# A change to a kernel

A Trainium2 kernel in raw Bass. Each change is traced through the code before it is run; then its result is given, and at the end why.

## The inputs

From the reference program:

~~~python
D_MODEL = 2048
BATCH = 1
SEQ = 256
DEPTH = 1
F32 = jnp.float32
CHUNK = 64
N_META = 16
N_MIXERS = 3
CONV_WIDTH = 31
MLA_HEADS = D_MODEL // 128
MLA_Q_LORA = D_MODEL // 4
MLA_KV_LORA = D_MODEL // 8
MLA_NOPE = 128
MLA_ROPE = 64
MLA_V = 128
ROPE_THETA = 10000.0
Q_BLOCK = 128
HGRN_HEAD_DIM = 128
HGRN_HEADS = D_MODEL // HGRN_HEAD_DIM
HGRN_BLOCK = 16
N_EXPERTS = 32
N_GROUPS = 4
EXPERTS_PER_GROUP = N_EXPERTS // N_GROUPS
TOP_K = 2
EXPERT_FF = D_MODEL // 4
MOE_BLOCK = 256
DEEPNORM_ALPHA = (2 * DEPTH) ** 0.25
DEEPNORM_BETA = (8 * DEPTH) ** -0.25
N_CONV_LAYERS = len(range(0, DEPTH, N_MIXERS))
N_MLA_LAYERS = len(range(1, DEPTH, N_MIXERS))
N_HGRN_LAYERS = len(range(2, DEPTH, N_MIXERS))
LN_EPS = 1e-5
RMS_EPS = 1e-6
kernel_name = 'hybrid_chunk_causal_conv_mla_hgrn2_moe'
~~~

The reference program's inputs, by name, type and shape:

~~~text
x: float32 [1, 256, 2048]
meta_tokens: float32 [16, 2048]
ln_mix_g: float32 [1, 2048]
ln_mix_b: float32 [1, 2048]
ln_ffn_g: float32 [1, 2048]
ln_ffn_b: float32 [1, 2048]
conv_pw1_w: float32 [1, 2048, 4096]
conv_pw1_b: float32 [1, 4096]
conv_dw_w: float32 [1, 31, 2048]
conv_dw_b: float32 [1, 2048]
conv_ln_g: float32 [1, 2048]
conv_ln_b: float32 [1, 2048]
conv_pw2_w: float32 [1, 2048, 2048]
conv_pw2_b: float32 [1, 2048]
mla_wdq: float32 [0, 2048, 512]
mla_q_norm_g: float32 [0, 512]
mla_wuq: float32 [0, 512, 3072]
mla_wdkv: float32 [0, 2048, 320]
mla_kv_norm_g: float32 [0, 256]
mla_wukv: float32 [0, 256, 4096]
mla_wo: float32 [0, 2048, 2048]
hgrn_w_in: float32 [0, 2048, 8192]
hgrn_lb_logits: float32 [1, 2048]
hgrn_norm_g: float32 [0, 128]
hgrn_wo: float32 [0, 2048, 2048]
router_w: float32 [2048, 32]
router_b: float32 [32]
moe_w_gate: float32 [1, 32, 2048, 512]
moe_w_up: float32 [1, 32, 2048, 512]
moe_w_down: float32 [1, 32, 512, 2048]
~~~

## The kernel

This version passes the check below. Parts that the changes do not touch are left out, as marked.

~~~python
import concourse.bass as bass
from concourse import mybir
from concourse.bass import ds
from contextlib import ExitStack
D = 2048
SEQ = 256
META = 16
LEN = META + SEQ
TAPS = 31
E = 32
GROUPS = 4
PER = E // GROUPS
FF = 512
P = 128
KT = D // P
TT = SEQ // P
SLOTS = 64
BLOCKS = SEQ // SLOTS
ALPHA = 2.0 ** 0.25
LN_EPS = 1e-5
PAD = TAPS - 1 - META
PAR = 5 + TAPS
RING = 12
RAW = 4
PARTS = 4
W1_CHUNKS = 2 * KT
W_CHUNKS = W1_CHUNKS + KT
QUAD = 4
QUADS = E // QUAD
# ... lines 30 to 32 left out
BEGUN = 2
SUMMED = 4
# ... lines 35 to 40 stand in the diff
SHIFT_TILES = KT - 2
SHIFTED = ((0, 4), (4, 8), (8, 12), (12, 14))
SQUARED = ((0, 4), (4, 8), (14, 15), (8, 12), (12, 14), (15, 16))
NORMED = ((0, 1), (1, 2), (2, 4), (4, 8), (8, 12), (12, 16))
def build(nc, xT_in, x_in, par_in, w1, w2, b2, ln1_g, ln1_b, ln2_g, ln2_b, rw_in, rb_in, wg, wu, wd, out):
    f32, bf16, u32, i32 = mybir.dt.float32, mybir.dt.bfloat16, mybir.dt.uint32, mybir.dt.int32
    f32r = mybir.dt.float32r
    ALU, ACT, AX = mybir.AluOpType, mybir.ActivationFunctionType, mybir.AxisListType
    ctx = ExitStack()
    with ctx:
        def sb(name, shape, dt=f32):
            return ctx.enter_context(nc.sbuf_tensor(name, shape, dt))
        def sem(name):
            return ctx.enter_context(nc.semaphore(name))
# ... lines 55 to 66 left out
        hT = xT[:, :, 0:SEQ]
        s_lo = under("s_lo", [P, KT, SEQ])
        conv = sb("conv", [P, KT, SEQ])
        x_hi = under("x_hi", [P, KT, LEN])
# ... lines 71 to 78 stand in the diff
        terms_r = under("terms_r", [P, TERMS, SEQ])
        terms = sb("terms", [P, TERMS, SEQ])
# ... lines 81 to 83 left out
        ones = sb("ones", [P, P])
        mean_w = sb("mean_w", [P, P])
        ident = sb("ident", [P, P])
# ... lines 87 to 90 left out
        before = sb("before", [P, P], bf16)
        ones_b = sb("ones_b", [P, P], bf16)
        rw = sb("rw", [P, KT * E])
        logit_parts = glu_sig[:, 0, 0:SEQ]
        norm_tmp = glu_sig[:, 1, 0:TT]
        rb = sb("rb", [P, E])
        stats = sb("stats", [P, TT, 4, 6])
        mv = sb("mv", [P, TT, 2])
        rstd = sb("rstd", [P, TT])
# ... lines 100 to 114 stand in the diff
        picked = sb("picked", [P, E])
        routed = sb("routed", [P, TT, E], bf16)
        rank = sb("rank", [P, TT, E])
        weight = sb("weight", [P, TT, E])
# ... lines 119 to 123 left out
        slot_no = sb("slot_no", [P, BLOCKS, SLOTS])
        pick = sb("pick", [P, TT, QUAD, SLOTS], f32r)
# ... lines 126 to 137 stand in the diff
        wd_end = wd.rearrange("e (f p) n -> e p f n", p=P)
        ps = ctx.enter_context(nc.psum_tensor("ps", [P, 8, 512], f32))
        def running(j):
            bank = 7 - j % 2
# ... lines 142 to 151 stand in the diff
        arrived_odd = sem("arrived_odd")
        first_used = sem("first_used")
        freed = [sem(f"freed{s}") for s in range(RING)]
        xT_in_s = [sem("xT_lo"), sem("xT_hi")]
        par_s, x_s, b2_s, gain_s, bias_s, rw_s, rb_s = (
            sem(n) for n in ("par_in", "x_in", "b2_in", "gain_in", "bias_in", "rw_in", "rb_in"))
# ... lines 158 to 162 left out
        w_used = sem("w_used")
        primed = sem("primed")
# ... lines 165 to 174 left out
        shift_ps, shifted = sem("shift_ps"), sem("shifted")
        centred = sem("centred")
        squared = sem("squared")
        var_in = sem("var_in")
# ... lines 179 to 181 left out
        pool_steps = sem("pool_steps")
        scaled = sem("scaled")
# ... lines 184 to 193 stand in the diff
        logit_sum = sem("logit_sum")
        scores_s = sem("scores")
# ... lines 196 to 199 left out
        weighted = sem("weighted")
# ... lines 201 to 203 left out
        x_sb = sem("x_sb")
# ... lines 205 to 215 left out
        total_0 = sem("total_0")
# ... lines 217 to 220 left out
        def wait(eng, s, value):
            if isinstance(value, int) and value <= 0:
                return
            eng.wait_ge(s, value)
# ... lines 225 to 277 left out
        def _(sp):
# ... lines 279 to 289 left out
            def pw2_chunk(k):
                n = W1_CHUNKS + k
                low_made(sp, n - RAW)
                sp.dma_start(ring[:, raw_slot(n), :], w2[k * P:(k + 1) * P, :]).then_inc(arrived[raw_slot(n)], 16)
# ... lines 294 to 299 stand in the diff
            for part in range(2):
                sp.dma_start(b2_rows[part:part + 1, :].bitcast(f32).rearrange("o (p k) -> o p k", k=KT),
                             b2_parts[:, part, :].bitcast(f32)).then_inc(b2_rows_s, 16)
            for k in range(RAW):
# ... lines 304 to 317 stand in the diff
                        for c in (2 * a, 2 * a + 1):
# ... lines 319 to 325 left out
                    src = w_v[ds(e, 1), a, :, :].rearrange("o p n -> (o p) n")
                    if (kind, a) == ("gate", 0) and in_advance(n):
                        continue
                    if (kind, a) == ("gate", 0) and not n_is_first(n):
                        odd = q % 2
                        sp.wait_ge(first_used, n)
# ... lines 332 to 335 left out
                    if in_halves(n) and kind != "down":
                        for half in range(2):
                            if (a, half) == (0, 1):
                                sp.wait_ge(first_used, n + 1)
# ... lines 340 to 382 left out
        def _(pool):
# ... lines 384 to 429 left out
            def shift_tiles(a, b):
                pool.wait_ge(kept, b)
                pool.wait_ge(shifted, 1)
                part = conv[:, a:b, :]
                nc.gpsimd.tensor_tensor(part, part, shift.rearrange("p (o t) -> p o t", o=1)
                                        .broadcast_to([P, b - a, SEQ]), ALU.subtract).then_inc(centred, 1)
            def inverse_root(count, dst, var):
                pool.wait_ge(var_ready, count)
                nc.gpsimd.tensor_tensor(dst, var, minus_half[:, 0:dst.shape[1]], ALU.pow).then_inc(root_made, 1)
# ... lines 439 to 449 left out
            for n in range(W1_CHUNKS + 2, W_CHUNKS):
# ... lines 451 to 462 stand in the diff
                cols = slice(c * 512, (c + 1) * 512)
                pool.wait_ge(scaled_r, c + 1)
                nc.gpsimd.tensor_tensor(result[:, 1, cols], result[:, 1, cols], bias[:, cols], ALU.add
                                        ).then_inc(out_pool, 1)
        @block.scalar
        def _(act):
            def preload(func):
                act.preload_act_table(func)
            def high(n, c):
                act.wait_ge(arrived[raw_slot(c)], 16 * (n - c) // RAW + 16 * (c // RAW) + 16)
                wait(act, w_used, n - PARTS + 1)
# ... lines 474 to 476 left out
            for half in range(2):
                high(half, half)
                act.wait_ge(xT_in_s[half], 16)
# ... lines 480 to 484 left out
            def gates_of(i):
                for j in range(4):
                    tile = 4 * i + j
                    last = isinstance(tile, int) and tile == KT - 1
                    at = tile * PAR
# ... lines 490 to 535 left out
            for c, (a, b) in enumerate(SQUARED):
# ... lines 537 to 540 left out
                nc.scalar.activation(squares[:, a:b, :], conv[:, a:b, :], ACT.Square).then_inc(squared, 1)
# ... lines 542 to 544 left out
            act.wait_ge(var_in, 1)
            nc.scalar.activation(rstd_c, var_c, ACT.Sqrt).then_inc(root, 1)
            preload(ACT.Silu)
            for k in range(KT):
# ... lines 549 to 551 left out
                nc.scalar.activation(conv[:, k, :], conv[:, k, :], ACT.Silu,
                                     scale=par[:, k * PAR + 3:k * PAR + 4],
# ... lines 554 to 580 stand in the diff
                    chunk_used(act, UP_END, n + 1)
                    wait(act, mid_done, n)
                    nc.scalar.activation(act_sb, ps_gu[:, q % 2 * 256:q % 2 * 256 + 256], ACT.Silu).then_inc(act_done, 1)
                    if q == QUAD - 1 and ends:
                        break
                    if q == QUAD - 1:
                        copy_x(i + 1)
                    chunk_used(act, DOWN_END, n + 1)
                    wait(act, add_ps, 8 * (2 * i + q // 2))
# ... lines 590 to 595 stand in the diff
            late = load_late(act)
# ... lines 597 to 624 left out
        def _(dve):
            n_step, n_root = [0], [0]
            def done(ins):
                n_step[0] += 1
                ins.then_inc(step, 1)
                dve.wait_ge(step, n_step[0])
# ... lines 631 to 662 left out
            def conv_tile(tile):
# ... lines 664 to 680 left out
                nc.vector.tensor_tensor(rest, sums_ab[0], rest, ALU.add).then_inc(taps, 1)
                dve.wait_ge(taps, count + DVE_TAPS + 1)
                if tile == KT - 1:
                    nc.vector.tensor_tensor(conv[:, tile, :], sums_ab[1], rest, ALU.add).then_inc(taps, 1)
                    return
                nc.vector.tensor_tensor(sums_ab[1], sums_ab[1], rest, ALU.add).then_inc(taps, 1)
                dve.wait_ge(taps, count + DVE_TAPS + 2)
                if tile >= SHIFT_TILES:
                    dve.wait_ge(shifted, 1)
                    nc.vector.tensor_tensor(conv[:, tile, :], sums_ab[1], shift, ALU.subtract).then_inc(taps, 1)
                elif tile == 0:
                    nc.vector.tensor_copy(total_c, sums_ab[1]).then_inc(taps, 1)
                else:
                    nc.vector.tensor_tensor(total_c, sums_ab[1], total_c, ALU.add).then_inc(taps, 1)
            make_u(0)
            for tile in range(KT):
                conv_tile(tile)
                if tile == 4:
# ... lines 699 to 704 stand in the diff
                a, b = NORMED[c]
                dve.wait_ge(centred, 4)
                part = conv[:, a:b, :]
                done(nc.vector.tensor_tensor(part, part, over_tiles(mean_sb, a, b), ALU.subtract))
            def scale_tiles(c):
                a, b = NORMED[c]
                part = conv[:, a:b, :]
                nc.vector.tensor_tensor(part, part, over_tiles(rstd_c, a, b), ALU.mult).then_inc(scaled, 1)
            def split_tiles(c):
                a, b = NORMED[c]
                dve.wait_ge(silu_c, b)
                nc.vector.tensor_copy(s_hi[:, a:b, :], conv[:, a:b, :]).then_inc(s_hi_s, 1)
                dve.wait_ge(s_hi_s, c + 1)
                nc.vector.tensor_tensor(s_lo[:, a:b, :], conv[:, a:b, :], s_hi[:, a:b, :].bitcast(f32),
                                        ALU.subtract).then_inc(s_lo_s, 1)
            dve.wait_ge(sums, 1)
            done(nc.vector.tensor_copy(mean_sb, ps_mean))
            done(nc.vector.tensor_tensor(newton, ps_mean, mean_sb, ALU.mult))
# ... lines 723 to 728 stand in the diff
            done(nc.vector.reciprocal(rstd_c, rstd_c))
# ... lines 730 to 733 left out
            for c in range(2, len(NORMED)):
                centre_tiles(c)
# ... lines 736 to 807 stand in the diff
                    sel[:, t, :].rearrange("p (g e) -> p g e", g=GROUPS),
                    gmark[:, t, :].rearrange("p (g o) -> p g o", o=1).broadcast_to([P, GROUPS, PER]), ALU.add)
            done(ins)
# ... lines 811 to 831 stand in the diff
                    pick[:, :, :, :],
                    slot_no[:, ds(block_of(QUAD * i), 1), :].rearrange("p (o i) s -> p o i s", o=1)
# ... lines 834 to 840 stand in the diff
                ins = nc.vector.tensor_scalar(more[:, b:b + 1], most[:, :], float(b * SLOTS), float(QUADS),
                                              ALU.is_gt, ALU.mult)
            done(ins)
            done(nc.vector.reduce_sum(quads_f[:, 0:1], more[:, :], AX.X))
            done(nc.vector.tensor_scalar(quads_f[:, 1:2], quads_f[:, 0:1], -1.0, None, ALU.add))
            done(nc.vector.tensor_scalar(quads_f[:, 2:3], quads_f[:, 0:1], 16.0, -24.0, ALU.mult, ALU.add))
# ... lines 847 to 852 stand in the diff
                                                   scale=1.0, scalar=0.0, op0=ALU.mult, op1=ALU.add,
                                                   accum_out=gates[:, k, t:t + 1]).then_inc(step, 1)
                    n_step[0] += 1
                    dve.wait_ge(step, n_step[0])
            done(nc.vector.tensor_tensor(gsum[:, :], gates[:, 0, :], gates[:, 1, :], ALU.add))
            done(nc.vector.reciprocal(gsum[:, :], gsum[:, :]))
            for k in range(2):
                ins = nc.vector.tensor_tensor(gates[:, k, :], gates[:, k, :], gsum[:, :], ALU.mult)
# ... lines 861 to 866 left out
            def add_rows(adds, banks):
                for k in banks:
                    dve.wait_ge(add_ps, adds + k + 1)
                    part = h[:, k // 4, k % 4 * 512:(k % 4 + 1) * 512]
                    nc.vector.tensor_tensor(part, part, ps_add[:, k % 2, :], ALU.add).then_inc(added, 1)
            def quad(i, ends=False, adds=None):
# ... lines 873 to 875 left out
                wait(dve, pT_ps, 2 * i)
                nc.vector.tensor_tensor(
                    pick_w[:, :, :, :], pick[:, :, :, :].bitcast(f32),
                    weight[:, :, ds(expert_of(QUAD * i), QUAD)].rearrange("p t (i o) -> p t i o", o=1)
                    .broadcast_to([P, TT, QUAD, SLOTS]), ALU.mult).then_inc(weighted, 1)
# ... lines 881 to 890 stand in the diff
                    combines = q % 2 == 0 and not (q == 0 and isinstance(i, int))
                    dve.wait_ge(act_done, n + 1)
                    wait(dve, midT_ps, n)
                    up = 256 - q % 2 * 256
                    nc.vector.tensor_tensor(mid, act_sb, ps_gu[:, up:up + 256], ALU.mult).then_inc(mid_done, 1)
# ... lines 896 to 902 left out
                    if q % 2 == 1:
                        dve.wait_ge(pT_ps, pair + 1)
                        wait(dve, add_ps, 8 * pair)
                        nc.vector.tensor_copy(pickT[:, :, :], ps_pT.rearrange("p (t c) -> p t c", t=TT)
# ... lines 907 to 912 stand in the diff
                                          ps_y[SLOTS:P, :, :].rearrange("p b n -> p (b n)")).then_inc(y_sb[1], 1)
# ... lines 914 to 932 left out
            def end_add(c):
                cols = slice(c * 512, (c + 1) * 512)
# ... lines 935 to 983 left out
        def _(pe):
# ... lines 985 to 1026 left out
            def squares_part(c):
                pe.wait_ge(squared, c + 1)
                for k in range(*SQUARED[c]):
                    mm = nc.tensor.matmul(ps_var, mean_w[:, :], squares[:, k, :], start=(k == 0),
# ... lines 1031 to 1039 left out
            nc.tensor.matmul(ps_shift, mean_w[:, :], total_c, start=True, stop=True).then_inc(shift_ps, 1)
            pe.wait_ge(b2_rows_s, 32)
# ... lines 1042 to 1047 stand in the diff
            for bank in range(2):
                prime_x(bank)
            pe.wait_ge(shifted, 1)
# ... lines 1051 to 1055 left out
            squares_part(5).then_inc(sums, 1)
            prime_x(3)
# ... lines 1058 to 1064 stand in the diff
            mm.then_inc(primed, 1)
            def pw2_part(t, k):
# ... lines 1067 to 1070 left out
                for at, (part, nb) in enumerate(order):
# ... lines 1072 to 1076 left out
                    mm = nc.tensor.matmul(ps[:, 4 * t + nb, :], s_part[:, k, t * P:(t + 1) * P],
                                          ring_r[:, slot, nb * 512:(nb + 1) * 512],
                                          start=False, stop=(k == KT - 1 and part == 2))
                    if k == KT - 1 and part == 2 and at < len(order) - (1 if t == 1 else 0):
                        mm.then_inc(pw2, 1)
                return mm
            for step_k in range(KT + PW2_LEAD):
# ... lines 1084 to 1088 left out
                if step_k >= PW2_LEAD:
                    k = step_k - PW2_LEAD
# ... lines 1091 to 1119 stand in the diff
            nc.tensor.matmul(ps[:, 2, E:2 * E], before[:, :], routed[:, 1, :], start=False, stop=True)
            nc.tensor.matmul(ps[:, 3, 0:E], ones_b[:, :], routed[:, 0, :], start=True, stop=False)
            nc.tensor.matmul(ps[:, 3, 0:E], ones_b[:, :], routed[:, 1, :], start=False, stop=True
                             ).then_inc(ranks_ps, 1)
            def gather(i, banks):
                pe.wait_ge(picked_s, i + 1)
                for b in banks:
                    wait(pe, x_sb, 8 * i + b - 1)
                    for kk in range(2):
                        for at, (part, t) in enumerate(((h_hi, 0), (h_hi, 1), (h_lo, 0), (h_lo, 1))):
                            mm = nc.tensor.matmul(ps_x[:, b % 2, kk * 256:(kk + 1) * 256],
                                                  part[:, t, 2 * b + kk, :],
# ... lines 1132 to 1137 stand in the diff
                pe.wait_ge(y_sb[0], rows)
                pe.wait_ge(y_sb[1], rows)
                pe.wait_ge(pT_sb, pairs)
                for k in banks:
                    t, cb = k // 4, k % 4
                    wait(pe, added, adds + max(k - 1, 0))
# ... lines 1144 to 1149 left out
            def end_down(c, n):
# ... lines 1151 to 1158 left out
                for f in range(4):
                    for g in range(2):
                        mm = nc.tensor.matmul(ps_y[g * SLOTS:(g + 1) * SLOTS, c % 2, 0:256],
# ... lines 1162 to 1173 left out
            def quad(i, ends=False, adds=None):
                if adds is None:
                    adds = 16 * i - 8 if not ends else last_adds
                for q in range(QUAD):
# ... lines 1178 to 1184 left out
                    for m in range(4):
# ... lines 1186 to 1201 left out
                        if q == 0:
                            pe.wait_ge(x_sb, 8 * i + 2 * m + 2)
                        for c in range(4):
                            for hh in range(2):
                                mm = nc.tensor.matmul(
# ... lines 1207 to 1210 left out
                        if m == 1:
                            mm.then_inc(first_used, 1)
# ... lines 1213 to 1219 stand in the diff
                        pe.wait_ge(weighted, i + 1)
                        wait(pe, pT_sb, pair)
                        for t in range(TT):
                            mm = nc.tensor.transpose(ps_pT[:, t * P:(t + 1) * P],
                                                     pick_w[:, t, q - 1:q + 1, :].rearrange("p i s -> p (i s)"),
                                                     ident[:, :])
                        mm.then_inc(pT_ps, 1)
# ... lines 1227 to 1229 left out
                    wait(pe, midT_sb, n)
                    for c in range(2):
                        src = mid[:, c * P:(c + 1) * P] if ends and q == QUAD - 1 else mid[:, c::2]
                        mm = nc.tensor.transpose(ps_mid[:, c * P:(c + 1) * P], src, ident[:, :])
                    mm.then_inc(midT_ps, 1)
# ... lines 1235 to 1247 left out
                    wait(pe, y_sb[0], n)
                    wait(pe, y_sb[1], n)
                    for f in range(4):
                        s = 8 + f
                        landed(8 + f // 2 * 2, n)
                        for nb in range(2):
                            for g in range(2):
                                mm = nc.tensor.matmul(ps_y[g * SLOTS:(g + 1) * SLOTS, nb, :],
                                                      midT[:, f % 2, (f // 2) * SLOTS:(f // 2 + 1) * SLOTS],
                                                      ring[:, s, g * 1024 + nb * 512:g * 1024 + (nb + 1) * 512],
# ... lines 1258 to 1266 stand in the diff
            late = load_late(pe)
            late_adds = load_late_adds(pe)
# ... lines 1269 to 1278 left out
def kernel(**inputs):
# ... lines 1280 to 1289 left out
    rw = inp["router_w"].reshape(KT, P, E).transpose(1, 0, 2).reshape(P, KT * E)
# ... lines 1291 to 1304 left out
~~~

## The check

Each version is built for the chip and then run in the instruction-level simulator with its race detector on. The run must end, and the outputs must be finite and agree with the reference within bounds. A version can fail by a data race, a semaphore race, a deadlock, NaN or inf, wrong values, a read of memory that it has not written, or a refusal by the build. The simulator fills memory that was never written with NaN and refuses most reads of bytes that still belong to an earlier tile.

## Change 1, to the kernel above

~~~diff
--- before.py
+++ after.py
@@ -35,6 +35,7 @@
 DVE_TAPS = TAPS - BEGUN - SUMMED
 AHEAD = 8
 WARM = 22
+AFTER_LOGITS = 12
 TERMS = 17
 PAIR_OF = (0, 1, 2, 1)
 TILE_OPS = DVE_TAPS + 3
@@ -71,8 +72,12 @@
         h = sb("h", [P, TT, D])
         gain_bias_r = under("gain_bias_r", [P, 2, D])
         b2_rows = gain_bias_r[0:2, 1, :]
-        gain_bias = sb("gain_bias", [P, 2, D])
-        gain, bias = gain_bias[:, 0, :], gain_bias[:, 1, :]
+        h_lo_all = sb("h_lo_all", [P, 2, D])
+        gain, bias = (conv[:, 8 * a:8 * a + 8, :].rearrange("p k t -> p (k t)") for a in range(2))
+        gain_cols, bias_cols = sb("gain_cols", [P, KT]), sb("bias_cols", [P, KT])
+        gain_k, bias_k = sb("gain_k", [P, KT]), sb("bias_k", [P, KT])
+        row_sums = sb("row_sums", [P, 2, E])
+        offset = sb("offset", [P, TT, E])
         par = sb("par", [P, KT * PAR])
         glu_sig = sb("glu_sig", [P, 2, LEN])
         u = sb("u", [P, 2, PAD + LEN])
@@ -100,15 +105,11 @@
         score = sb("score", [P, TT, E])
         sel = sb("sel", [P, TT, E])
         top8 = sb("top8", [P, TT, GROUPS, 8])
-        gscore = sb("gscore", [P, TT, GROUPS])
         gbest = sb("gbest", [P, TT])
-        gmark = sb("gmark", [P, TT, GROUPS])
-        gfirst = sb("gfirst", [P, TT])
         grank = sb("grank", [P, GROUPS])
         sel_in = sb("sel_in", [P, TT, E])
         best = sb("best", [P, TT, 8])
         best_at = sb("best_at", [P, TT, 8], u32)
-        best_f = sb("best_f", [P, TT, 2])
         hot = sb("hot", [P, 2, TT, E])
         gates = sb("gates", [P, 2, TT])
         gsum = sb("gsum", [P, TT])
@@ -126,12 +127,13 @@
         pick_w = sb("pick_w", [P, TT, QUAD, SLOTS])
         pickT = sb("pickT", [P, TT, P])
         h_hi = terms_r[:, 0:16, :].rearrange("p (t b) (a n) -> p t (b a) n", t=TT, a=2)
-        h_lo = s_lo[:, :, :].rearrange("p (t b) (a n) -> p t (b a) n", t=TT, a=2)
+        h_lo = gain_bias_r[:, :, :].rearrange("p t (k n) -> p t k n", n=P)
         def by_k(t, g):
             return h[:, t, g * 1024:(g + 1) * 1024].rearrange("p (n c) -> p c n", c=8)
-        xgT = gain_bias[:, :, :].rearrange("p a (k i s) -> p (a k) i s", i=QUAD, s=SLOTS)
+        xgT = conv[:, :, :].rearrange("p k (i s) -> p k i s", i=QUAD)
         y_all = sb("y", [P, D])
         y = y_all[:, :]
+        bias_rw = pick_w[:, :, :, :].rearrange("p t i s -> p (t i s)")
         act_sb, mid = u[:, 0, 0:256], u[:, 1, 0:256]
         midT = par[:, 0:256].rearrange("p (c s) -> p c s", c=2)
         result = ring[:, 0:TT, :]
@@ -142,10 +144,20 @@
             return ps[:, bank, 0:SEQ], ps[:, bank, SEQ:2 * SEQ]
         def products_of(j):
             return terms[:, SUMMED * (j % 2):SUMMED * (j % 2) + SUMMED, :]
+        ps_sums = ps[:, 5, SEQ:SEQ + 2 * E]
+        ps_raw = ps[:, 6, 0:TT * E].rearrange("p (t e) -> p t e", t=TT)
+        ps_score, ps_hot, ps_rank0 = (ps[:, 7, a * TT * E:(a + 1) * TT * E].rearrange("p (t e) -> p t e", t=TT)
+                                      for a in range(3))
+        small = 3 * TT * E
+        gscore, gmark = (ps[:, 7, small + a * TT * GROUPS:small + (a + 1) * TT * GROUPS]
+                         .rearrange("p (t g) -> p t g", t=TT) for a in range(2))
+        gfirst = ps[:, 7, small + 2 * TT * GROUPS:small + 2 * TT * GROUPS + TT]
+        best_f = ps[:, 7, small + 32:small + 32 + 2 * TT].rearrange("p (t k) -> p t k", t=TT)
         ps_shift, ps_mean, ps_var = ps[:, 5, 0:SEQ], ps[:, 5, 0:SEQ], ps[:, 4, 0:SEQ]
         ps_end = ps[:, 4:6, :]
         ps_gain = ps[:, 0:3, :]
         SCALED_BANK = (6, 7, 3, 4)
+        ROWS_BANK = (6, 4)
         ps_gu, ps_mid, ps_pT = ps[:, 0, :], ps[:, 1, 0:256], ps[:, 1, 256:512]
         ps_y, ps_x, ps_add = ps[:, 2:4, :], ps[:, 4:6, :], ps[:, 6:8, :]
         arrived = [sem(f"arrived{s}") for s in range(RING)]
@@ -184,10 +196,14 @@
         silu_c = sem("silu_c")
         pw2 = sem("pw2")
         step = sem("step")
-        h_ready = sem("h_ready")
+        cols_s = sem("cols_in")
+        rows_sum_in, sums_ps, sums_sb = sem("rows_sum_in"), sem("sums_ps"), sem("sums_sb")
+        raw_sb = sem("raw_sb")
+        rows_ps = sem("rows_ps")
+        normed = sem("normed")
         hT_ps = sem("hT_ps")
         hT_sb = sem("hT_sb")
-        h_hi_0, h_lo_0, h_split_1 = sem("h_hi_0"), sem("h_lo_0"), sem("h_split_1")
+        h_hi_s, h_lo_s = sem("h_hi"), sem("h_lo")
         logits_T = sem("logits_T")
         logits = sem("logits")
         logit_sb = sem("logit_sb")
@@ -294,6 +310,14 @@
             xT_v = xT_in.rearrange("(k p) t -> p k t", p=P)
             pw1_chunks(0, xT_v)
             sp.dma_start(b2_cols[:, :], b2.rearrange("o (p k) -> (o p) k", k=KT)).then_inc(b2_s, 16)
+            sp.dma_start(rw[:, :], rw_in).then_inc(rw_s, 16)
+            sp.dma_start(rb[:, :], rb_in.broadcast_to([P, E])).then_inc(rb_s, 16)
+            for dst, src in ((gain_cols, ln1_g), (bias_cols, ln1_b)):
+                sp.dma_start(dst[:, :], src.rearrange("o (k p) -> p (o k)", p=P),
+                             allow_slow_non_contiguous=True).then_inc(cols_s, 16)
+            for dst, src in ((gain_k, ln1_g), (bias_k, ln1_b)):
+                sp.dma_start(dst[:, :].rearrange("p (g c) -> p g c", g=2),
+                             src.rearrange("o (g p c) -> p (o g) c", g=2, c=8)).then_inc(cols_s, 16)
             with sp.Fori(1, KT // 4) as i:
                 pw1_chunks(i)
             sp.wait_ge(b2_lo, 1)
@@ -304,14 +328,8 @@
                 pw2_chunk(k)
             sp.wait_ge(w_used, W1_CHUNKS)
             sp.dma_start(h[:, :, :], x_in.rearrange("(t p) d -> p t d", p=P)).then_inc(x_s, 16)
-            sp.dma_start(gain, ln1_g.broadcast_to([P, D])).then_inc(gain_s, 16)
-            sp.dma_start(rw[:, :], rw_in).then_inc(rw_s, 16)
-            sp.dma_start(rb[:, :], rb_in.broadcast_to([P, E])).then_inc(rb_s, 16)
             for k in range(RAW, KT):
                 pw2_chunk(k)
-                if k == RAW + 3:
-                    sp.wait_ge(primed, 1)
-                    sp.dma_start(bias, ln1_b.broadcast_to([P, D])).then_inc(bias_s, 16)
             def expert_chunks(n, e, q, ends=False):
                 for kind, a, s in LOADS:
                     if ends and kind == "down":
@@ -451,12 +469,13 @@
                 low(n, n % 4)
             for t in range(TT):
                 inverse_root(1 + t, rstd[:, t:t + 1], mv[:, t, 1:2])
-            pool.wait_ge(h_hi_0, 2)
-            pool.wait_ge(w_used, W_CHUNKS)
-            for g in range(2):
+            pool.wait_ge(primed, 1)
+            for n in range(4):
+                t, g = n % 2, n // 2
                 part = slice(8 * g, 8 * g + 8)
-                nc.gpsimd.tensor_tensor(h_lo[:, 0, part, :], by_k(0, g), h_hi[:, 0, part, :].bitcast(f32),
-                                        ALU.subtract).then_inc(h_lo_0, 1)
+                pool.wait_ge(h_hi_s, n + 1)
+                nc.gpsimd.tensor_tensor(h_lo[:, t, part, :], by_k(t, g), h_hi[:, t, part, :].bitcast(f32),
+                                        ALU.subtract).then_inc(h_lo_s, 1)
             inverse_root(1 + TT, rstd[:, :], mv[:, :, 1])
             pool.wait_ge(bias2_s, 16)
             for c in range(4):
@@ -554,27 +573,42 @@
                                      bias=par[:, k * PAR + 4:k * PAR + 5]).then_inc(silu_c, 1)
             for n in range(W1_CHUNKS + PARTS + 1, W_CHUNKS):
                 high(n, n)
+            preload(ACT.Sigmoid)
+            for n in range(4 * TT):
+                if n < 7:
+                    act.wait_ge(pw2, n + 1)
+                else:
+                    act.wait_ge(w_used, W_CHUNKS)
+                nc.scalar.activation(h[:, n // 4, n % 4 * 512:(n % 4 + 1) * 512], ps[:, n, :], ACT.Copy
+                                     ).then_inc(raw_sb, 1)
             for n in range(4):
                 t, half = n // 2, n % 2
-                if n == 2:
-                    for g in range(2):
-                        nc.scalar.activation(h_hi[:, 0, 8 * g:8 * g + 8, :], by_k(0, g), ACT.Copy).then_inc(h_hi_0, 1)
-                    act.wait_ge(logits, 1)
-                    nc.scalar.activation(logit_parts[:, 0:P], ps[:, 0, 0:P], ACT.Copy).then_inc(logit_sb, 1)
                 act.wait_ge(hT_ps, n + 1)
                 nc.scalar.activation(hT[:, 8 * half:8 * half + 8, t * P:(t + 1) * P],
                                      ps[:, 4 * t + 2 * half:4 * t + 2 * half + 2, :]
                                      .rearrange("p b (k c) -> p (b k) c", c=P), ACT.Copy).then_inc(hT_sb, 1)
-            preload(ACT.Sigmoid)
+            act.wait_ge(logits, 1)
+            nc.scalar.activation(logit_parts[:, 0:P], ps[:, 0, 0:P], ACT.Copy).then_inc(logit_sb, 1)
+            def high_rows(n):
+                t, g = n % 2, n // 2
+                act.wait_ge(normed, t + 1)
+                nc.scalar.activation(h_hi[:, t, 8 * g:8 * g + 8, :], by_k(t, g), ACT.Copy).then_inc(h_hi_s, 1)
+            high_rows(0)
             act.wait_ge(logit_sum, 1)
-            nc.scalar.activation(score[:, :, :], score[:, :, :], ACT.Sigmoid).then_inc(scores_s, 1)
+            nc.scalar.activation(ps_score, ps_raw, ACT.Sigmoid).then_inc(scores_s, 1)
+            nc.scalar.activation(score[:, :, :], ps_raw, ACT.Sigmoid).then_inc(scores_s, 1)
+            for n in range(1, 4):
+                high_rows(n)
             preload(ACT.Silu)
             def copy_x(i):
                 chunk_used(act, UP_END, QUAD * i)
                 for b in range(8):
                     act.wait_ge(x_ps, 8 * i + b + 1)
-                    nc.scalar.activation(xgT[:, 2 * b:2 * b + 2, :, :], ps_x[:, b % 2, :].rearrange(
-                        "p (k i s) -> p k i s", k=2, s=SLOTS), ACT.Copy).then_inc(x_sb, 1)
+                    for k in (2 * b, 2 * b + 1):
+                        ins = nc.scalar.activation(xgT[:, k, :, :].rearrange("p i s -> p (i s)"),
+                                                   ps_x[:, b % 2, k % 2 * 256:(k % 2 + 1) * 256], ACT.Identity,
+                                                   scale=gain_k[:, k:k + 1], bias=bias_k[:, k:k + 1])
+                    ins.then_inc(x_sb, 1)
             def quad(i, ends=False):
                 for q in range(QUAD):
                     n = QUAD * i + q
@@ -590,6 +624,7 @@
                     half = slice(q % 2 * SLOTS, (q % 2 + 1) * SLOTS)
                     nc.scalar.activation(y[half, 0:1024], ps_y[0:SLOTS, :, :].rearrange("p b n -> p (b n)"), ACT.Copy
                                          ).then_inc(y_sb[0], 1)
+            act.wait_ge(cols_s, 64)
             copy_x(0)
             quad(0)
             quads = load_quads(act)
@@ -699,6 +734,12 @@
                     dve.wait_ge(b2_hi, 1)
                     nc.vector.tensor_tensor(b2_parts[:, 1, :], b2_cols[:, :], b2_parts[:, 0, :].bitcast(f32),
                                             ALU.subtract).then_inc(b2_lo, 1)
+                    dve.wait_ge(rw_s, 16)
+                    dve.wait_ge(cols_s, 64)
+                    rw_k = rw[:, :].rearrange("p (k e) -> p k e", e=E)
+                    for cols, dst in ((bias_cols, bias_rw.rearrange("p (k e) -> p k e", e=E)), (gain_cols, rw_k)):
+                        nc.vector.tensor_tensor(dst, rw_k, cols[:, :].rearrange("p (k o) -> p k o", o=1)
+                                                .broadcast_to([P, KT, E]), ALU.mult).then_inc(rows_sum_in, 1)
             def over_tiles(row, a, b):
                 return row.rearrange("p (o t) -> p o t", o=1).broadcast_to([P, b - a, SEQ])
             def centre_tiles(c):
@@ -723,6 +764,8 @@
             dve.wait_ge(sums, 2)
             nc.vector.scalar_tensor_tensor(out=var_c, in0=ps_var, scalar=LN_EPS, in1=newton,
                                            op0=ALU.add, op1=ALU.subtract).then_inc(var_in, 1)
+            dve.wait_ge(sums_ps, 1)
+            nc.vector.tensor_copy(row_sums[:, :, :].rearrange("p a e -> p (a e)"), ps_sums).then_inc(sums_sb, 1)
             for c in range(2):
                 centre_tiles(c)
             dve.wait_ge(root, 1)
@@ -736,72 +779,57 @@
                 scale_tiles(c)
                 split_tiles(c - 1)
             split_tiles(len(NORMED) - 1)
-            def norm_stats(t, src, bank_done):
+            def norm_stats(t):
                 for c in range(4):
-                    bank_done(c)
-                    ins = nc.vector.bn_stats(stats[:, t, c, :], src[:, c])
+                    dve.wait_ge(raw_sb, 4 * t + c + 1)
+                    ins = nc.vector.bn_stats(stats[:, t, c, :], h[:, t, c * 512:(c + 1) * 512])
                 done(ins)
                 done(nc.vector.bn_aggr(mv[:, t, :], stats[:, t, :, :].rearrange("p c s -> p (c s)")))
                 nc.vector.tensor_scalar(mv[:, t, 1:2], mv[:, t, 1:2], LN_EPS, None, ALU.add).then_inc(var_ready, 1)
+            def logit_offset(t):
                 inverse_root(rstd[:, t:t + 1], mv[:, t, 1:2], norm_tmp)
-            def norm_apply(t, ready, src, scaled_by_gain, dst):
-                first = []
-                for c in range(5):
-                    if c < 4:
-                        nc.vector.scalar_tensor_tensor(out=scaled_by_gain[:, c, :], in0=src[:, c, :],
-                                                       scalar=mv[:, t, 0:1], in1=gain[:, c * 512:(c + 1) * 512],
-                                                       op0=ALU.subtract, op1=ALU.mult).then_inc(step, 1)
-                        n_step[0] += 1
-                        first.append(n_step[0])
-                    if c > 0:
-                        cols = slice((c - 1) * 512, c * 512)
-                        dve.wait_ge(step, first[c - 1])
-                        nc.vector.scalar_tensor_tensor(out=dst[:, cols], in0=scaled_by_gain[:, c - 1, :],
-                                                       scalar=rstd[:, t:t + 1], in1=bias[:, cols],
-                                                       op0=ALU.mult, op1=ALU.add).then_inc(ready, 1)
-            dve.wait_ge(gain_s, 16)
-            dve.wait_ge(bias_s, 16)
-            for t in range(TT):
-                def bank_done(c):
-                    if 4 * t + c < 7:
-                        dve.wait_ge(pw2, 4 * t + c + 1)
-                    else:
-                        dve.wait_ge(w_used, W_CHUNKS)
-                norm_stats(t, ps[:, 4 * t:4 * t + 4, :], bank_done)
-                banks = ps[:, 4 * t:4 * t + 4, :]
-                norm_apply(t, h_ready, banks, banks, h[:, t, :])
-            dve.wait_ge(h_ready, 4 * TT)
-            for g in range(2):
-                nc.vector.tensor_copy(h_hi[:, 1, 8 * g:8 * g + 8, :], by_k(1, g)).then_inc(h_split_1, 1)
-            for g in range(2):
-                part = slice(8 * g, 8 * g + 8)
-                dve.wait_ge(h_split_1, g + 1)
-                nc.vector.tensor_tensor(h_lo[:, 1, part, :], by_k(1, g), h_hi[:, 1, part, :].bitcast(f32), ALU.subtract
-                                        ).then_inc(h_split_1, 1)
+                done(nc.vector.tensor_scalar(offset[:, t, :], row_sums[:, 1, :], mv[:, t, 0:1], rstd[:, t:t + 1],
+                                             ALU.mult, ALU.mult))
+                done(nc.vector.tensor_tensor(offset[:, t, :], row_sums[:, 0, :], offset[:, t, :], ALU.subtract))
+            def normalise(t):
+                dve.wait_ge(hT_ps, 2 + 2 * t)
+                nc.vector.tensor_scalar(h[:, t, :], h[:, t, :], mv[:, t, 0:1], rstd[:, t:t + 1],
+                                        ALU.subtract, ALU.mult).then_inc(normed, 1)
+            dve.wait_ge(sums_sb, 1)
+            norm_stats(0)
+            logit_offset(0)
+            norm_stats(1)
+            normalise(0)
+            logit_offset(1)
+            normalise(1)
             dve.wait_ge(logits, 2)
             nc.vector.tensor_copy(logit_parts[:, P:2 * P], ps[:, 1, 0:P]).then_inc(logit_sb, 1)
             dve.wait_ge(logits_T, 1)
-            nc.vector.tensor_reduce(score[:, :, :], ps[:, 2, 0:SEQ].rearrange("p (t g e) -> p t e g", t=TT, g=4),
-                                    AX.X, ALU.add).then_inc(logit_sum, 1)
+            done(nc.vector.tensor_reduce(ps_raw, ps[:, 2, 0:SEQ].rearrange("p (t g e) -> p t e g", t=TT, g=4),
+                                         AX.X, ALU.add))
+            for t in range(TT):
+                ins = nc.vector.scalar_tensor_tensor(out=ps_raw[:, t, :], in0=ps_raw[:, t, :], scalar=rstd[:, t:t + 1],
+                                                     in1=offset[:, t, :], op0=ALU.mult, op1=ALU.add)
+            ins.then_inc(logit_sum, 1)
             dve.wait_ge(consts, N_CONSTS)
             dve.wait_ge(rb_s, 16)
             dve.wait_ge(scores_s, 1)
             rb_b = rb[:, :].rearrange("p (o e) -> p o e", o=1).broadcast_to([P, TT, E])
-            done(nc.vector.tensor_tensor(sel[:, :, :], score[:, :, :], rb_b, ALU.add))
+            done(nc.vector.tensor_tensor(sel[:, :, :], ps_score, rb_b, ALU.add))
             for t in range(TT):
                 for g in range(GROUPS):
                     ins = nc.vector.max(top8[:, t, g, :], sel[:, t, g * PER:(g + 1) * PER])
             done(ins)
-            done(nc.vector.tensor_tensor(gscore[:, :, :], top8[:, :, :, 0], top8[:, :, :, 1], ALU.add))
-            done(nc.vector.tensor_reduce(gbest[:, :], gscore[:, :, :], AX.X, ALU.max))
+            done(nc.vector.tensor_reduce(gscore, top8[:, :, :, 0:2], AX.X, ALU.add))
+            done(nc.vector.tensor_reduce(gbest[:, :], gscore, AX.X, ALU.max))
             gb = gbest[:, :].rearrange("p (t o) -> p t o", o=1).broadcast_to([P, TT, GROUPS])
             gr = grank[:, :].rearrange("p (o g) -> p o g", o=1).broadcast_to([P, TT, GROUPS])
-            done(nc.vector.tensor_tensor(gmark[:, :, :], gscore[:, :, :], gb, ALU.is_equal))
-            done(nc.vector.tensor_tensor(gmark[:, :, :], gmark[:, :, :], gr, ALU.mult))
-            done(nc.vector.tensor_reduce(gfirst[:, :], gmark[:, :, :], AX.X, ALU.max))
-            gf = gfirst[:, :].rearrange("p (t o) -> p t o", o=1).broadcast_to([P, TT, GROUPS])
-            done(nc.vector.tensor_tensor(gmark[:, :, :], gr, gf, ALU.is_equal))
-            done(nc.vector.tensor_scalar(gmark[:, :, :], gmark[:, :, :], -1.0, 1e30, ALU.add, ALU.mult))
+            done(nc.vector.tensor_tensor(gmark, gscore, gb, ALU.is_equal))
+            done(nc.vector.tensor_tensor(gmark, gmark, gr, ALU.mult))
+            done(nc.vector.tensor_reduce(gfirst, gmark, AX.X, ALU.max))
+            gf = gfirst.rearrange("p (t o) -> p t o", o=1).broadcast_to([P, TT, GROUPS])
+            done(nc.vector.tensor_tensor(gmark, gr, gf, ALU.is_equal))
+            done(nc.vector.tensor_scalar(gmark, gmark, -1.0, 1e30, ALU.add, ALU.mult))
             for t in range(TT):
                 ins = nc.vector.tensor_tensor(
                     sel_in[:, t, :].rearrange("p (g e) -> p g e", g=GROUPS),
@@ -811,21 +839,21 @@
             for t in range(TT):
                 done(nc.vector.max(best[:, t, :], sel_in[:, t, :]))
                 done(nc.vector.max_index(best_at[:, t, :], best[:, t, :], sel_in[:, t, :]))
-            done(nc.vector.tensor_copy(best_f[:, :, :], best_at[:, :, 0:2]))
+            done(nc.vector.tensor_copy(best_f, best_at[:, :, 0:2]))
             no_b = expert_no[:, :].rearrange("p (o e) -> p o e", o=1).broadcast_to([P, TT, E])
             for k in range(2):
-                ins = nc.vector.tensor_tensor(hot[:, k, :, :], no_b,
+                ins = nc.vector.tensor_tensor((ps_hot, hot[:, 1, :, :])[k], no_b,
                                               best_f[:, :, k:k + 1].broadcast_to([P, TT, E]), ALU.is_equal)
             done(ins)
-            nc.vector.tensor_tensor(routed[:, :, :], hot[:, 0, :, :], hot[:, 1, :, :], ALU.add
+            nc.vector.tensor_tensor(routed[:, :, :], ps_hot, hot[:, 1, :, :], ALU.add
                                     ).then_inc(routed_s, 1)
             dve.wait_ge(routed_s, 1)
             dve.wait_ge(ranks_ps, 1)
             ps_rank = ps[:, 2, 0:TT * E].rearrange("p (t e) -> p t e", t=TT)
-            done(nc.vector.scalar_tensor_tensor(out=rank[:, :, :], in0=ps_rank, scalar=1.0,
+            done(nc.vector.scalar_tensor_tensor(out=ps_rank0, in0=ps_rank, scalar=1.0,
                                                 in1=routed[:, :, :], op0=ALU.add, op1=ALU.mult))
-            done(nc.vector.tensor_scalar(rank[:, :, :], rank[:, :, :], -1.0, None, ALU.add))
-            def pick_slots(i):
+            done(nc.vector.tensor_scalar(ps_rank0, ps_rank0, -1.0, None, ALU.add))
+            def pick_slots(i, rank=rank):
                 wait(dve, x_ps, 8 * i)
                 wait(dve, weighted, i)
                 nc.vector.tensor_tensor(
@@ -834,7 +862,9 @@
                     .broadcast_to([P, TT, QUAD, SLOTS]),
                     rank[:, :, ds(expert_of(QUAD * i), QUAD)].rearrange("p t (i o) -> p t i o", o=1)
                     .broadcast_to([P, TT, QUAD, SLOTS]), ALU.is_equal).then_inc(picked_s, 1)
-            pick_slots(0)
+            pick_slots(0, rank=ps_rank0)
+            done(nc.vector.tensor_copy(rank[:, :, :], ps_rank0))
+            done(nc.vector.tensor_copy(hot[:, 0, :, :], ps_hot))
             done(nc.vector.reduce_max(most[:, :], ps[:, 3, 0:E], AX.X))
             nc.vector.memset(more[:, 0:1], float(QUADS))
             for b in range(1, BLOCKS):
@@ -847,6 +877,7 @@
             done(nc.vector.tensor_scalar(quads_f[:, 3:4], quads_f[:, 0:1], float(MID_QUAD - QUADS), None, ALU.add))
             done(nc.vector.tensor_scalar(quads_f[:, 4:5], quads_f[:, 3:4], 16.0, -8.0, ALU.mult, ALU.add))
             nc.vector.tensor_copy(quads_i[:, :], quads_f[:, :]).then_inc(pairs_s, 1)
+            dve.wait_ge(scores_s, 2)
             for k in range(2):
                 for t in range(TT):
                     nc.vector.tensor_tensor_reduce(out=picked[:, :], in0=score[:, t, :], in1=hot[:, k, t, :],
@@ -881,10 +912,7 @@
                 if not ends:
                     pick_slots(i + 1)
                 if isinstance(i, int):
-                    dve.wait_ge(h_lo_0, 2)
-                    dve.wait_ge(h_split_1, 4)
-                    nc.vector.tensor_scalar(h[:, :, :], h[:, :, :], ALPHA, None, ALU.mult).then_inc(total_0, 1)
-                    dve.wait_ge(total_0, 1)
+                    dve.wait_ge(h_lo_s, 4)
                 for q in range(QUAD):
                     n = QUAD * i + q
                     pair = 2 * i + q // 2
@@ -907,6 +935,17 @@
                                               ).then_inc(pT_sb, 1)
                     if q == QUAD - 1 and ends:
                         break
+                    if isinstance(i, int) and q < 2:
+                        dve.wait_ge(rows_ps, q + 1)
+                        part = h[:, :, q * 1024:(q + 1) * 1024]
+                        gain_1, bias_1 = (ps[:, bank:bank + 2, :].rearrange("p (o b) n -> p o (b n)", o=1)
+                                          .broadcast_to([P, TT, 1024]) for bank in ROWS_BANK)
+                        nc.vector.scalar_tensor_tensor(out=part, in0=part, scalar=ALPHA, in1=gain_1,
+                                                       op0=ALU.mult, op1=ALU.mult).then_inc(total_0, 1)
+                        dve.wait_ge(total_0, 2 * q + 1)
+                        nc.vector.scalar_tensor_tensor(out=part, in0=bias_1, scalar=ALPHA, in1=part,
+                                                       op0=ALU.mult, op1=ALU.add).then_inc(total_0, 1)
+                        dve.wait_ge(total_0, 2 * q + 2)
                     chunk_used(dve, DOWN_END, n + 1)
                     wait(dve, add_ps, 8 * pair)
                     nc.vector.tensor_copy(y[q % 2 * SLOTS:(q % 2 + 1) * SLOTS, 1024:2048],
@@ -1042,6 +1081,13 @@
             pe.wait_ge(made, KT)
             for bank in range(4):
                 prime_bias(bank)
+            pe.wait_ge(rows_sum_in, 2)
+            pe.wait_ge(shifted, 1)
+            for a, part in enumerate((bias_rw, rw[:, :])):
+                for k in range(KT):
+                    mm = nc.tensor.matmul(ps_sums[:, a * E:(a + 1) * E], ones[:, :], part[:, k * E:(k + 1) * E],
+                                          start=(k == 0), stop=(k == KT - 1))
+            mm.then_inc(sums_ps, 1)
             for c in range(2):
                 squares_part(c)
             pe.wait_ge(x_s, 16)
@@ -1058,7 +1104,7 @@
             for bank in (6, 7):
                 prime_bias(bank)
                 prime_x(bank)
-            pe.wait_ge(var_in, 1)
+            pe.wait_ge(sums_sb, 1)
             for bank in (4, 5):
                 prime_bias(bank)
                 mm = prime_x(bank)
@@ -1091,29 +1137,28 @@
                     pw2_part(1, k).then_inc(w_used, 1)
             def keep_clock(count):
                 for _ in range(count):
-                    mm = nc.tensor.matmul(ps[:, 3, :], ident[:, :], h[:, 0, 0:512], start=True, stop=True)
+                    mm = nc.tensor.matmul(ps[:, 3, 0:P], ones[:, :], ones[:, :], start=True, stop=True)
                 return mm
-            pe.wait_ge(rw_s, 16)
             for t in range(TT):
                 for k in range(KT):
                     if k % 4 == 0:
-                        pe.wait_ge(h_ready, 4 * t + k // 4 + 1)
+                        pe.wait_ge(raw_sb, 4 * t + k // 4 + 1)
                     mm = nc.tensor.transpose(ps[:, 4 * t + k // 4, (k % 4) * P:(k % 4 + 1) * P],
                                              h[:, t, k * P:(k + 1) * P], ident[:, :])
                     if k % 8 == 7:
                         mm.then_inc(hT_ps, 1)
+            for t in range(TT):
                 pe.wait_ge(hT_sb, 2 + 2 * t)
                 for k in range(KT):
                     cg = k % 4
                     mm = nc.tensor.matmul(ps[cg * E:(cg + 1) * E, t, 0:P], rw[:, k * E:(k + 1) * E],
                                           hT[:, k, t * P:(t + 1) * P], start=(k < 4), stop=(k >= KT - 4))
                 mm.then_inc(logits, 1)
-                pe.wait_ge(logit_sb, t + 1)
+            pe.wait_ge(logit_sb, TT)
+            for t in range(TT):
                 mm = nc.tensor.transpose(ps[:, 2, t * P:(t + 1) * P], logit_parts[:, t * P:(t + 1) * P], ident[:, :])
-                if t == 0:
-                    keep_clock(4)
             mm.then_inc(logits_T, 1)
-            keep_clock(4).then_inc(first_used, 1)
+            keep_clock(AFTER_LOGITS).then_inc(first_used, 1)
             pe.wait_ge(routed_s, 1)
             nc.tensor.matmul(ps[:, 2, 0:E], before[:, :], routed[:, 0, :], start=True, stop=True)
             nc.tensor.matmul(ps[:, 2, E:2 * E], ones_b[:, :], routed[:, 0, :], start=True, stop=False)
@@ -1132,6 +1177,15 @@
                                                   pick[:, t, :, :].rearrange("p i s -> p (i s)"),
                                                   start=(at == 0), stop=(at == 3))
                     mm.then_inc(x_ps, 1)
+            def rows_part(half):
+                wait(pe, total_0, 2 * half)
+                for bank, cols in zip(ROWS_BANK, (gain_cols, bias_cols)):
+                    for k in range(8):
+                        at = 8 * half + k
+                        mm = nc.tensor.matmul(ps[:, bank + k // 4, k % 4 * P:(k % 4 + 1) * P],
+                                              cols[:, at:at + 1].broadcast_to([P, P]), ident[:, :],
+                                              start=True, stop=True)
+                mm.then_inc(rows_ps, 1)
             def landed(s, n):
                 pe.wait_ge(arrived[s], 16 * (landed_before(s) + n) + 16)
             def combine(rows, pairs, adds, banks):
@@ -1213,7 +1267,16 @@
                         elif half == 1 or n_is_first(n):
                             mm.then_inc(freed[s + 2], 1)
                         if n_is_first(n) and m < 2:
+                            if m == 0:
+                                pe.wait_ge(h_lo_s, 4)
                             gather(0, range(4 + 2 * m, 6 + 2 * m))
+                    if isinstance(i, int) and q < 2:
+                        if q == 0:
+                            pe.wait_ge(x_sb, 8)
+                            pe.wait_ge(weighted, 1)
+                        rows_part(q)
+                    if isinstance(i, int) and q == 2:
+                        pe.wait_ge(total_0, 4)
                     if combines:
                         combine(n, pair, (adds, 16 * i)[q // 2], range(0, 4))
                     if q % 2 == 1:
@@ -1258,9 +1321,7 @@
                                                       start=(f == 0), stop=(f == 3))
                         if f % 2 == 1:
                             mm.then_inc(freed[s], 1)
-            pe.wait_ge(h_hi_0, 2)
-            pe.wait_ge(h_split_1, 4)
-            pe.wait_ge(h_lo_0, 2)
+            pe.wait_ge(h_lo_s, 2)
             gather(0, range(0, 4))
             quad(0)
             quads = load_quads(pe)
~~~

### Trace

1. The hunks, in order.
- Constants: `AFTER_LOGITS`.
- SBUF: `h_lo_all` takes `gain_bias`'s place over `gain_bias_r`; `gain`, `bias` and `xgT` become views of `conv`; `gain_cols`, `bias_cols`, `gain_k`, `bias_k`, `row_sums`, `offset` are new; `bias_rw` lies in `pick_w`.
- PSUM: `ps_sums` (bank 5), `ps_raw` (bank 6), router scratch (bank 7), `ROWS_BANK` (6, 4).
- Semaphores: `cols_s`, `rows_sum_in`, `sums_ps`, `sums_sb`, `raw_sb`, `rows_ps`, `normed`, `h_hi_s`, `h_lo_s`.
- SP: early loads of router and gain columns; full ln1 row loads go.
- Pool: four h_lo pieces.
- ACT: raw PSUM copies, hT, h_hi, two sigmoids, affine `copy_x`.
- DVE: scaled router weights, statistics from h, offsets, in-place normalise, PSUM scratch, residual gain and bias.
- PE: row sums, new transpose order, `rows_part`, new gather waits.

2. Column layouts. `gain_cols` uses "o (k p) -> p (o k)", channel k*128+p, matching rw's `reshape(KT, P, E)`. `gain_k` uses "o (g p c) -> p (o g) c" with c=8: channel g*1024+p*8+c at column 8g+c. `by_k` places h channel g*1024+n*8+c at tile 8g+c, position n, and gather puts n on the partition of `xgT[:, k]`. Example: k=9, p=3 is channel 1024+24+1=1049 on both sides. All four DMAs give 64 on `cols_s`, and both waits on it, on ACT and DVE, are for the full 64, so no partial count is trusted.

3. Router algebra. DVE writes `bias_rw` = rw*bias first, then rw = rw*gain in place. The reversed order would lose the original rw, but the tuple lists bias first. Sums give row 0 = sum(bias*rw), row 1 = sum(gain*rw). `offset` = row0 - row1*mean*rstd, and logit = rstd*raw + offset. That is the normalised logit. The removed `pe.wait_ge(rw_s, 16)` is covered: DVE waits for `rw_s`, and PE waits `rows_sum_in` 2.

4. Bank 5 sharing. `ps_sums` occupies columns 256 to 319; shift and mean use 0 to 255. Its `start=(k == 0)` clears the bank's written bits. Would that damage an open group? `ps_shift` is a finished single matmul, and PE waits `shifted`. Mean uses the same cells as shift, so it cannot be open before the shift has been read; its matmuls are in left-out lines. The second sum group's start clears bits of a completed first group, which leaves the data intact. DVE copies the sums after `sums` 2 and `sums_ps`. The replacement of `var_in` by `sums_sb` holds: the sums copy follows the variance read on VectorE, whose queue the Trainium skill describes as strict FIFO, so banks 4 and 5 are free when primed.

5. Raw rows. For n=0, ACT waits `pw2` 1 and copies bank 0 into h; n=6 waits 7; n=7 waits `w_used` W_CHUNKS. h held x for `prime_x`, but every prime precedes pw2 on PE. PE transposes bank 4t+k//4 only after `raw_sb` reaches that bank's number plus one. So ACT has left the bank that PE overwrites.

6. Normalise in place. Could it change h under a transpose? `dve.wait_ge(hT_ps, 2 + 2 * t)`: t=0 waits 2, t=1 waits 4; two increments per t. The bn_stats reads precede on DVE. rstd comes through `inverse_root` inside `logit_offset`, called before each normalise.

7. Wait cycle. PE issues all 16*2 transposes, needing only `raw_sb`. ACT then makes four hT pieces, PE forms both logits, ACT copies one and DVE the other, so `logit_sb` reaches 2. `high_rows(0)` needs `normed` 1, which precedes `logits` 2 on DVE. No cycle appears.

8. Split rows. Order n=0..3 gives (t,g) = (0,0),(1,0),(0,1),(1,1) on ACT and Pool alike. `gather(0, range(0,4))` reads tiles 0 to 7, g=0, both t: `h_lo_s` 2 suffices. Tiles 8 to 15 come after `h_lo_s` 4 at m=0. h_lo overlays `b2_rows`; Pool waits `primed`, after the last prime_bias. The old h_lo memory, s_lo, is no longer written, so dropping the `w_used` wait costs nothing.

9. PSUM scratch operands. Bank 7 offsets: score 0-63, hot 64-127, rank 128-191, gscore 192-199, gmark 200-207, gfirst 208-209, best_f 224-227: disjoint and fp32. The Trainium skill says a second PSUM tensor input of a VectorE instruction reads as zeros. Checked: gscore with gbest (SBUF), gmark with grank, grank with gfirst, sel with gmark, expert_no with best_f, ps_hot with hot[1], ps_rank with routed, slot_no with ps_rank0, ps_raw with offset. Each has one PSUM input.

10. Collisions around the sigmoids. ACT's first reads bank 6 and writes bank 7; DVE touches bank 7 only after `scores_s` 1. The second sigmoid reads bank 6 alone while DVE works in bank 7. DVE waits `scores_s` 2 before reading `score`. `keep_clock` writes bank 3, whose hT contents were read by `hT_sb` 4.

11. Late copies. `pick_slots(0, rank=ps_rank0)` runs before `rank` and `hot[:, 0]` are copied to SBUF, and both copies precede the gate reductions and `pick_slots(1)`. `pick_w` as `bias_rw` was read before `sums_ps`, well before `weighted`.

12. `rows_part`. PE, q=0, waits `x_sb` 8 (ACT has left banks 4 and 5) and `weighted` 1 (DVE has left bank 7; `scores_s` 2 covers bank 6). Output column n of tile `at` equals cols[n, at], channel at*128+n. q=1 waits `total_0` 2, and q=2 waits 4 before combine. DVE waits `rows_ps` q+1; its q=0 rows need only earlier PE work, so PE's wait at q=1 ends. Each stt has one PSUM input. Result: ALPHA*(h*gain+bias), after `h_lo_s` 4, before `add_rows`.

13. `xgT` in `conv`. conv shares memory with s_lo, read by pw2 matmuls; `copy_x` follows `x_ps`, issued after them on PE and completed in order. The later ln2 loads overlay xgT just as the old gain_bias view did; their waits are in left-out lines. Empty slots now carry bias rather than zero, but their pickT columns are zero.

14. Space: `h_lo_all` equals the removed 16 KiB; the additions are some hundreds of bytes and small tiles leave, so growth is slight.

15. The riskiest access is `rows_part` writing banks 4 to 7 amid quad 0; `pe.wait_ge(x_sb, 8)`, `pe.wait_ge(weighted, 1)` and the `total_0` waits close it. No fault was found; the remaining risk lies in left-out waits. The forecast is a pass.

Verdict before the run: it passes the check (chance of passing: 82 in 100).

### Result

The version passed the check. It also gave the right result on a Trainium2 chip.

## Why change 1 passed

A near version failed with a semaphore race:

~~~text
SemaphoreRace: DVE (I-3071) increments semaphore 183:logit_sb from 1 to 2 and is not ordered after PE (I-5506)'s wait for it >= 1, which can be met by Activation (I-1514) (incremented it to 1) and also by this update: on hardware the wait may pass after either.
~~~

From that version to this one:

~~~diff
--- before.py
+++ after.py
@@ -1155,6 +1155,6 @@
                                           hT[:, k, t * P:(t + 1) * P], start=(k < 4), stop=(k >= KT - 4))
                 mm.then_inc(logits, 1)
+            pe.wait_ge(logit_sb, TT)
             for t in range(TT):
-                pe.wait_ge(logit_sb, t + 1)
                 mm = nc.tensor.transpose(ps[:, 2, t * P:(t + 1) * P], logit_parts[:, t * P:(t + 1) * P], ident[:, :])
             mm.then_inc(logits_T, 1)
~~~

The near version broke at the router's logit transposes. The logits matmuls for both `t` now come before any wait on `logit_sb`. ACT copies the first half of `logit_parts` after `act.wait_ge(logits, 1)`. DVE copies the second half after `dve.wait_ge(logits, 2)`. Each adds 1 to `logit_sb`, and nothing orders the two copies.

The near version waited `pe.wait_ge(logit_sb, t + 1)` inside the transpose loop. Its wait for 1 could be met by either increment. The message names this: DVE's increment "is not ordered after PE (I-5506)'s wait for it >= 1, which can be met by Activation (I-1514)" and also by DVE's. If DVE came first, PE could transpose the first half before ACT had written it.

The passing line, `pe.wait_ge(logit_sb, TT)` with TT = 2, needs both increments, so their order is irrelevant. The rule, from the message, is that a wait must not be satisfiable by alternative unordered increments.

In the kernel before the change, the wait for 1 stood between the two logits groups. DVE needed `logits` 2, which PE issued only after that wait, so its increment could not come early.

The trace in hindsight. The forecast was right. Two reasons are misstated. Step 8 says that `s_lo` "is no longer written": only the `h_lo` split, Pool's and DVE's, has left it, while `split_tiles` still writes it before the pw2 matmuls and, by step 13, `copy_x` writes the same memory through `conv`. Step 13 says that the `pickT` columns of empty slots are zero: `pickT` is `pick_w` transposed, so a slot is a row (a partition) there, and it is that row which is zero. Step 7 came nearest to the deciding place: it says "ACT copies one and DVE the other, so `logit_sb` reaches 2". It tested only for a wait cycle, and did not ask which engine's increment could meet a lower wait. Step 15 instead ranked `rows_part` as riskiest.

Step 13 takes the memory shared by `conv` and `s_lo`, and the later ln2 loads, from left-out lines. Step 4 leaves the mean matmuls to left-out lines. The pass shows no race on these in the simulator, and the chip run gave the right result.

To carry over. When a matmul loop is split so that a wait no longer stands between its groups, check each wait on a semaphore that two engines increment: it must need all the increments, unless something still orders the later one after the earlier wait, or after the increments which that wait counts.
